# A change to a kernel

A Trainium2 kernel in raw Bass. Each change is traced through the code before it is run; then its result is given, and at the end why.

## The inputs

From the reference program:

~~~python
D_MODEL = 1024
BATCH = 1
SEQ = 256
DEPTH = 2
CHUNK = 64
EPS = 1e-6
ROPE_BASE = 10000.0
RET_HEADS = 4
RET_DIM = 128
RET_VDIM = 128
ATT_HEADS = 8
ATT_DIM = 64
ATT_LEFT_CHUNKS = 8
REL_CLIP = 128
REL_SIZE = CHUNK - 1 + REL_CLIP + 1
SB_HEADS = 16
SB_DIM = 64
SB_BLOCK = 128
N_EXPERTS = 16
N_GROUPS = 4
TOP_K = 2
D_EXPERT = 512
N_EVEN = (DEPTH + 1) // 2
N_ODD = DEPTH // 2
RET_W = RET_HEADS * RET_DIM
RET_VW = RET_HEADS * RET_VDIM
ATT_W = ATT_HEADS * ATT_DIM
EVEN_IN = 2 * RET_W + 2 * RET_VW + 3 * ATT_W
EVEN_MIX = RET_VW + ATT_W
EVEN_SPLITS = (RET_W, 2 * RET_W, 2 * RET_W + RET_VW, 2 * RET_W + 2 * RET_VW,
               2 * RET_W + 2 * RET_VW + ATT_W, 2 * RET_W + 2 * RET_VW + 2 * ATT_W)
SB_W = SB_HEADS * SB_DIM
ODD_IN = 3 * SB_W
HEAD_DIM = 64
N_A_LAYERS = DEPTH // 2
N_B_LAYERS = DEPTH - N_A_LAYERS
MEM_LEN = 256
MEM_HEADS = 4
MEM_W = MEM_HEADS * HEAD_DIM
RWKV_HEADS = (D_MODEL - MEM_W) // HEAD_DIM
RWKV_W = RWKV_HEADS * HEAD_DIM
BLOCK = 128
def setup_inputs(seed=0):
    out = dict(first_inputs(seed))
    for name, value in second_inputs(seed + 1).items():
        if name != "x":
            out[name + "_2"] = value
    return out
def setup_inputs(seed=0):
    import zlib
    import numpy as np
    out = dict(_drawn_inputs(seed))
    spreads = {}
    factors = {'att_q_norm_g': 8.0,
     'att_k_norm_g': 3.64,
     'ffn_pre_norm_2': 4.765,
     'mix_norm_2': 3.517,
     'ffn_post_norm_2': 5.769,
     'mem_norm_2': 8.0,
     'mem_q_norm_2': 8.0,
     'mem_k_norm_2': 8.0,
     'a_w_up_2': 5.368,
     'a_a0_2': 3.176,
     'a_kk_scale_2': 64.0,
     'a_k_a_2': 6.016,
     'a_lnx_g_2': 52.633,
     'a_lnx_b_2': 64.0,
     'b_q_norm_2': 8.0,
     'kv_norm_2': 22.355,
     'kv_k_norm_2': 21.697,
     'rel_bias_2': 17.36}
    for name, (base, spread) in spreads.items():
        noise = np.random.default_rng([zlib.crc32(name.encode()), seed]).standard_normal(out[name].shape)
        drawn = base * np.exp(spread * noise) if base else spread * noise
        out[name] = __import__('jax').numpy.asarray(drawn.astype(out[name].dtype))
    for name, factor in factors.items():
        out[name] = (out[name] * factor).astype(out[name].dtype)
    return out
~~~

## The kernel

This version passes the check below. Parts that the changes do not touch are left out, as marked.

~~~python
from contextlib import ExitStack
import math
import numpy as np
import concourse.bass as bass
from concourse import mybir
F32 = mybir.dt.float32
F32R = mybir.dt.float32r
BF16 = mybir.dt.bfloat16
U32 = mybir.dt.uint32
I32 = mybir.dt.int32
ALU = mybir.AluOpType
ACT = mybir.ActivationFunctionType
AX = mybir.AxisListType
P = 128
T = 256
NT = T // P
D = 1024
KD = D // P
# ... lines 19 to 21 left out
RAW, EXTRA = 3, 3
PIECE = 2048
# ... lines 24 to 30 left out
NE = 16
# ... lines 32 to 41 stand in the diff
    + [("down", FFN_CHUNKS - 1)]
# ... lines 43 to 47 left out
ADA_ROWS = [(0, 1), (2,), (3, 4), (5,)]
ADA_ORDER = [(s, i, t, j) for s, js in enumerate(ADA_ROWS) for t in range(KD) for i, j in enumerate(js)]
ADA_ENDS = [sum(KD * len(js) for js in ADA_ROWS[:s + 1]) for s in range(len(ADA_ROWS))]
# ... lines 51 to 55 left out
def constants():
# ... lines 57 to 63 stand in the diff
    keep = np.concatenate([
# ... lines 65 to 104 left out
class Plan:
    def __init__(self):
        self.pieces = []
        self.held = [None] * (RAW + EXTRA)
        self.loads = [0] * (RAW + EXTRA)
        self.slot = 0
        self.ada_order = []
        self.gemms = {}
# ... lines 113 to 122 stand in the diff
            self.slot = (s + 1) % RAW
    def rwkv(self):
        self.pieces.append(dict(kind="rwkv", what=0, slot=0, after=[self.held[0], self.held[1]], landed=0))
        self.held[0] = self.held[1] = ("rwkv_over", 1)
        self.slot = 2
# ... lines 128 to 130 left out
    def gemm(self, name, width, deep=KD, feat=(), between=()):
        g = dict(base=self.gemm_chunks, n=-(-width // 512), width=width, pieces=[], parts=[], split=self.split, deep=deep)
        between = list(between)
        for c in range(g["n"]):
# ... lines 135 to 137 left out
            parts = [(lo, cols, k0, ks) for lo in range(0, w, cols) for k0 in range(0, deep, ks)]
# ... lines 139 to 152 left out
    def swiglu(self, name, n):
        first = len(self.pieces)
        self.swi[name] = dict(base=self.swi_chunks, n=n, first=first, no=len(self.ffn), split=self.split,
                              pieces=list(range(first, first + 3 * n)))
        for kind, c in FFN_ORDER:
            self.split += 1
# ... lines 159 to 186 stand in the diff
    p = Plan()
    for row in range(KD):
# ... lines 189 to 198 stand in the diff
    p.gemm("a_out", D)
# ... lines 200 to 206 left out
PL = plan()
STAGES = {**PL.gemms, **PL.swi}
NORMS = ["n_mem", "n_even", "n_moe0", "n_odd", "n_moe1", "n_pre0", "n_mix0", "n_post0", "n_kv", "n_mix1", "n_post1"]
SHIFTED = ["n_even", "n_moe0", "n_odd", "n_moe1"]
# ... lines 211 to 216 left out
HT, XN, PROJ, ROWS, WORK = 0, 2048, 4096, 11264, 15360
POOL = 24576
X_STEPS = {"even_out": "resid", "moe0": "halves", "odd_out": "resid", "moe1": "halves", "pre0": "tokens",
           "a_out": "resid", "post0": "tokens", "pre1": "tokens", "b_out": "resid", "post1": "tokens"}
X_PIECES = {"resid": 2, "halves": 3, "tokens": 3}
X_BASE = {nm: sum(X_PIECES[k] for k in list(X_STEPS.values())[:i]) for i, nm in enumerate(X_STEPS)}
X_NEW = {nm: i + 1 for i, nm in enumerate(X_STEPS)}
NORM_OF = {"n_moe0": "even_out", "n_odd": "moe0", "n_moe1": "odd_out", "n_pre0": "moe1", "n_mix0": "pre0",
# ... lines 225 to 229 left out
    src = NORM_OF[nm]
    kind, at, new = X_STEPS[src], X_BASE[src], ("x_new", X_NEW[src])
# ... lines 232 to 245 left out
JOB_BASE = {"att": 0, "mem0": 8, "mem1": 12, "dil": 16}
def build(nc, a, out):
    ctx = ExitStack()
    with ctx:
# ... lines 250 to 252 left out
        def sem(name):
            if name not in sems:
                sems[name] = ctx.enter_context(nc.semaphore(name))
            return sems[name]
        scratch_bias = nc.dram_tensor("bias_rows", [20, 512], F32, kind="Internal").ap()
# ... lines 258 to 260 left out
        w_lo = sb("w_lo", [P, RAW, PIECE], F32R)
        h_both = sb("h_both", [P, 2, KD, T], F32R)
        h_hi, h_lo = h_both[:, 0], h_both[:, 1]
# ... lines 264 to 279 left out
        psum = ctx.enter_context(nc.psum_tensor("psum", [P, 8, 512], F32))
        def bank(b, n=1):
            return psum[:, b, :] if n == 1 else psum[:, b:b + n, :].rearrange("p b n -> p (b n)")
        def view(off, *dims):
            n = int(np.prod(dims))
            v = pool[:, off:off + n]
            if len(dims) == 2:
                return v.rearrange("p (a b) -> p a b", a=dims[0])
            if len(dims) == 3:
                return v.rearrange("p (a b c) -> p a b c", a=dims[0], b=dims[1])
            return v
# ... lines 291 to 295 left out
        ident = K["ident"]
# ... lines 297 to 300 left out
        grow = [[view(ROWS + 2048 * l + 1024 * j, D) for j in range(2)] for l in range(2)]
        def piece(n):
            s = PL.pieces[n]["slot"]
            return ring[:, s * PIECE:(s + 1) * PIECE] if s < RAW else view(PROJ + PIECE * (s - RAW), PIECE)
# ... lines 305 to 345 left out
        for nm, first, last in (("n_pre0", 4, 3), ("n_post0", 4, None), ("n_post1", 4, None), ("n_odd", None, 3), ("n_mix0", None, 3),
                                ("n_mix1", None, 3)):
# ... lines 348 to 388 left out
        comb_b = view(WORK, 4, T)
# ... lines 390 to 397 stand in the diff
        hid = [view(WORK + 4096, 2, HC), view(WORK + 4608, 2, HC)]
        comb_t = view(WORK + 5120, T)[0:NE, :]
# ... lines 400 to 427 left out
        gate = view(HT, NT, 768)
# ... lines 429 to 433 left out
        turn = pool[:, ROWS + 1536:ROWS + 3840].rearrange("p (w c n) -> p w c n", w=2, c=3)
# ... lines 435 to 541 left out
        def _(sp):
# ... lines 543 to 555 left out
            def static_piece(n):
# ... lines 557 to 570 left out
                elif kind == "rwkv":
                    for m, (o, src) in enumerate((
# ... lines 573 to 575 left out
                        rows = rwkv_par[64:P] if m == 1 else rwkv_par[0:src.shape[0]]
# ... lines 577 to 580 left out
            def moe(name):
                m, layer = PL.swi[name], int(name[-1])
                sp.wait_ge(sem("order"), layer + 1)
                group = [sp.value_load(order_i[0:1, 0:1], min_val=0, max_val=3)]
                for n in range(m["first"], m["first"] + 6 * NE):
                    if n == m["first"] + 3:
                        group += [sp.value_load(order_i[0:1, r:r + 1], min_val=0, max_val=3) for r in range(1, 4)]
                    pc = PL.pieces[n]
                    kind, (_, c, half) = pc["kind"], pc["what"]
# ... lines 590 to 596 stand in the diff
                    else:
                        w = a[{"egate": "exp_w_gate", "eup": "exp_w_up"}[kind]][layer, 4 * group[1 + c // 4] + c % 4]
                        load(n, w.rearrange("(k p) n -> p k n", p=P)[:, 4 * half:4 * half + 4, :], 4)
            n = 0
            while n < len(PL.pieces):
                kind, what = PL.pieces[n]["kind"], PL.pieces[n]["what"]
# ... lines 603 to 716 left out
            pl.wait_ge(sem("w_used"), PL.done_at[PL.gemms["b_q"]["base"]])
# ... lines 718 to 724 left out
        def flat(v):
            return v if len(v.shape) == 2 else v.rearrange("p a b -> p (a b)")
# ... lines 727 to 761 left out
        def _(pe):
# ... lines 763 to 835 left out
                        pe.wait_ge(sem("w_lo"), g["split"] + n + 1)
# ... lines 837 to 860 left out
                        m.then_inc(sem("w_used"), 1)
# ... lines 862 to 869 left out
                    pe.wait_ge(sem("w_lo"), U0 + n + 1)
# ... lines 871 to 886 left out
                    m.then_inc(sem("w_used"), 1)
                def down(c):
                    n, end = FFN_AT["down", c], c == FFN_CHUNKS - 1
                    pe.wait_ge(sem("w_lo"), U0 + n + 1)
# ... lines 891 to 903 left out
                    m.then_inc(sem("w_used"), 1)
# ... lines 905 to 945 left out
                            pe.wait_ge(sem("mod_rows_in"), 1)
# ... lines 947 to 990 left out
            def gate_row_1(s, b):
                pe.wait_ge(sem("ada1_used"), ADA_ENDS[s])
                pe.wait_ge(sem("ada_b_in"), 64 if s == 1 else 96)
                for h in range(2):
                    m = pe.matmul(bank(b + h), K["ones"], ada_sums[s][:, 512 * h:512 * h + 512], start=True, stop=True)
                m.then_inc(sem("mod_rows"), 1)
# ... lines 997 to 1118 left out
            def moe(nm):
# ... lines 1120 to 1128 left out
                        pe.wait_ge(sem("w_lo"), U0 + n + 1)
# ... lines 1130 to 1137 left out
                        pe.wait_ge(sem("w_lo"), U0 + 1)
# ... lines 1139 to 1142 left out
                        m.then_inc(sem("w_used"), 1)
# ... lines 1144 to 1150 left out
                    m.then_inc(sem("w_used"), 1)
                def wide_down(c):
                    n = at["down", c, 0]
                    pe.wait_ge(sem("w_lo"), U0 + n + 1)
                    pe.wait_ge(sem("hid_ready"), G0 + c + 2)
                    if layer == 0 and c == 0:
                        pe.wait_ge(sem("mod_rows_in"), 2)
                    wh, wl = halves(n, D)
                    hh, hl = hid_hi[:, c % 2], hid_lo[:, c % 2]
                    for f in range(2):
                        for t in range(NT):
                            ts = slice(P * t, P * t + P)
                            for h in range(2):
                                o, hs = bank(2 * t + h), slice(512 * h, 512 * h + 512)
                                last = c == WIDE - 1 and f == 1
                                pe.matmul(o, hh[:, f, ts], wh[:, f, hs], start=c == 0 and f == 0, stop=False)
# ... lines 1167 to 1177 stand in the diff
                    m.then_inc(sem("gathered"), 1)
                pe.wait_ge(sem("h_split_lo"), SPLIT_BASE["n_" + nm] + 4)
# ... lines 1180 to 1191 stand in the diff
                    for t in range(NT):
                        m = pe.matmul(bank(7)[:, T + 4 * r:T + 4 * r + 4], sel[:, t, P * r:P * r + P],
                                      comb_tok[:, NE * t + 4 * r + 4:NE * t + 4 * r + 8], start=t == 0, stop=t == NT - 1)
# ... lines 1195 to 1219 stand in the diff
                        pe.wait_ge(sem("hid_ready"), G0 + i + 1)
                    for half in range(2):
                        n = at[kind, e, half]
                        pe.wait_ge(sem("w_lo"), U0 + n + 1)
# ... lines 1224 to 1230 left out
                        m.then_inc(sem("w_used"), 1)
                def turn(e):
                    pe.wait_ge(sem("weighted"), SPARSE * layer + e + 1)
                    if e == 0:
                        pe.wait_ge(sem("wide_in"), layer + 1)
                    else:
                        pe.wait_ge(sem("hid_ready"), G0 + WIDE + e + 1)
                    for f in range(4):
# ... lines 1239 to 1248 stand in the diff
                        wh, wl = halves(n, D)
                        for f in range(2):
# ... lines 1251 to 1257 stand in the diff
                                m = pe.matmul(o, hl, wh[:, f, hs], start=False, stop=last)
# ... lines 1259 to 1271 stand in the diff
                        turn(e - 1)
                    expert_up("eup", e)
                    if e > 0:
                        expert_down(e - 1)
# ... lines 1276 to 1295 stand in the diff
            moe("moe0")
            norm("n_odd")
            def scores(s):
# ... lines 1299 to 1302 left out
                for j in range(NT):
                    for e in range(2):
                        rows, cols = slice(64 * e, 64 * e + 64), slice(P * j, T)
# ... lines 1306 to 1650 left out
        def _(act):
            done = [0]
            def step(ins):
                done[0] += 1
                ins.then_inc(sem("act_step"), 1)
                act.wait_ge(sem("act_step"), done[0])
# ... lines 1657 to 1748 left out
                        act.wait_ge(sem("w_used"), PL.done_at[G])
# ... lines 1750 to 1804 left out
                act.wait_ge(sem(f"landed{pc['slot']}"), pc["landed"] + 64 * turn)
                if not isinstance(n, int) or s["split"] + n > 2:
                    act.wait_ge(sem("w_used"), s["split"] + n - 2)
# ... lines 1808 to 1822 left out
                    act.wait_ge(sem("w_used"), U0 + FFN_AT[kind, c] + 1)
# ... lines 1824 to 1867 left out
            def row_moved(n, b):
                act.wait_ge(sem("mod_rows"), n)
                act.activation(grow[1][n - 3], bank(b, 2), ACT.Copy).then_inc(sem("mod_rows_in"), 1)
# ... lines 1871 to 1904 left out
                    act.activation(grow[0][0], bank(6, 2), ACT.Copy).then_inc(sem("mod_rows_in"), 1)
# ... lines 1906 to 1918 left out
            def router(layer):
                act.wait_ge(sem("router_ps"), layer + 1)
                act.activation(rt_sc, bank(4)[:, 0:2 * NE], ACT.Sigmoid).then_inc(sem("router_sig"), 1)
                if layer == 0:
# ... lines 1923 to 1934 stand in the diff
                    gain, shift = NGAIN[norm_nm][:, k:k + 1], NSHIFT[norm_nm][:, k:k + 1]
# ... lines 1936 to 1945 stand in the diff
                    if c == 0:
                        split(3)
                        act.wait_ge(sem("sel_T_ps"), 2 * layer + 1)
# ... lines 1949 to 1968 stand in the diff
                    act.activation(flat(hid_hi[:, e % 2]), bank(2), ACT.Copy).then_inc(sem("hid_round"), 1)
                slots(0)
                slots(1)
                for e in range(SPARSE):
# ... lines 1973 to 1980 stand in the diff
                    act.wait_ge(sem("hid_ready"), G0 + WIDE + min(e, 1))
# ... lines 1982 to 1988 stand in the diff
            router(0)
            moe("moe0", "n_moe0")
# ... lines 1991 to 2164 left out
        def _(dve):
            done = [0]
            def step(ins):
                done[0] += 1
                ins.then_inc(sem("dve_step"), 1)
                dve.wait_ge(sem("dve_step"), done[0])
# ... lines 2171 to 2246 left out
                        dve.wait_ge(sem("w_used"), PL.done_at[G])
# ... lines 2248 to 2282 left out
                                    dve.wait_ge(sem("w_used"), PL.done_at[G])
# ... lines 2284 to 2366 left out
                dve.tensor_tensor(w_lo[:, slot, :], piece(s["pieces"][r]), w_hi[:, slot, :].bitcast(F32),
                                  ALU.subtract).then_inc(sem("w_lo"), 1)
# ... lines 2369 to 2423 left out
                        dve.wait_ge(sem("w_used"), U0 + 3 * FFN_CHUNKS)
# ... lines 2425 to 2441 left out
                dve.wait_ge(sem(f"landed{PL.pieces[no]['slot']}"), PL.pieces[no]["landed"])
# ... lines 2443 to 2449 left out
            def ada_part(n):
                s, i, t, j = ADA_ORDER[n]
                buf = ADA_BUF[n]
                dve.wait_ge(sem(f"ada1_landed{buf}"), ADA_LANDED[n])
                part = ada_sums[s][:, D * i:D * i + D]
                if t > 0:
                    dve.wait_ge(sem("ada1_used"), n + 1 - len(ADA_ROWS[s]))
                elif len(ADA_ROWS[s]) == 1:
                    dve.wait_ge(sem("ada_b_in"), 64 if s == 1 else 96)
                if t == 0 and len(ADA_ROWS[s]) == 2:
                    dve.tensor_scalar(part, ada_in(n), csilu[:, 0:1], None, ALU.mult).then_inc(sem("ada1_used"), 1)
                else:
                    dve.scalar_tensor_tensor(out=part, in0=ada_in(n), scalar=csilu[:, t:t + 1], in1=part,
                                             op0=ALU.mult, op1=ALU.add).then_inc(sem("ada1_used"), 1)
# ... lines 2464 to 2547 left out
            dve.wait_ge(sem("mod_rows_in"), 1)
# ... lines 2549 to 2557 left out
            def router(layer):
# ... lines 2559 to 2601 left out
                dve.tensor_copy(order_i[:, :], order_f).then_inc(sem("order"), 1)
# ... lines 2603 to 2614 left out
                place, place_own, place_tok = small[:, 256:264], small[:, 264:272], small[:, 272:274]
# ... lines 2616 to 2624 left out
                dve.tensor_copy(comb_t, bank(5)[0:NE, 0:T]).then_inc(sem("comb_T"), 1)
                step(dve.tensor_tensor(place[:, 4:8], place[:, 4:8], sums[:, 0:4], ALU.add))
                step(dve.tensor_tensor(place_own, place, gpick, ALU.mult))
# ... lines 2628 to 2647 stand in the diff
                    dve.wait_ge(sem("w_used"), U0 + at["up", c, 0] + 1)
                    h = hid[c % 2]
# ... lines 2650 to 2656 stand in the diff
                    dve.tensor_copy(flat(hid_hi[:, c % 2]), flat(h)).then_inc(sem("hid_round"), 1)
# ... lines 2658 to 2660 left out
                def gathered(k):
                    dve.wait_ge(sem("gathered"), 8 * layer + k + 1)
                    gain, shift = NGAIN[norm_nm][:, k:k + 1], NSHIFT[norm_nm][:, k:k + 1]
                    dve.tensor_scalar(slots_a[:, k, :], bank(7)[:, 0:T], gain, shift, ALU.mult, ALU.add)
                    dve.tensor_scalar(slots_b[:, k, :], bank(7)[:, T:T + P], gain, shift, ALU.mult, ALU.add)\
                       .then_inc(sem("side_dve"), 1)
# ... lines 2667 to 2674 stand in the diff
                    split(n)
                    if n > 0:
                        ada_parts(0, n - 1)
# ... lines 2678 to 2698 stand in the diff
                        split(n + 5)
# ... lines 2700 to 2703 left out
                def turned(e):
                    i = WIDE + e
                    dve.wait_ge(sem("hid_round"), G0 + i + 1)
                    dve.tensor_tensor(flat(hid_lo[:, e % 2]), bank(2), flat(hid_hi[:, e % 2]).bitcast(F32), ALU.subtract)\
# ... lines 2708 to 2714 stand in the diff
                    dve.wait_ge(sem("scatter_ps"), 8 * layer + u + 1)
                    dve.tensor_tensor(x[:, t, cols], x[:, t, cols], bank((0, 1, 3, 0)[u]), ALU.add)\
                       .then_inc(sem("scattered"), 1)
                for e in range(SPARSE):
# ... lines 2719 to 2721 left out
                    if e == 0:
                        if layer == 1:
                            dve.wait_ge(sem("mod_rows_in"), 4)
                        dve.wait_ge(sem("w_used"), U0 + at["down", WIDE - 1, 0] + 1)
# ... lines 2726 to 2728 left out
                    if e == 3:
                        dve.wait_ge(sem("wide_in"), layer + 1)
                        for t in range(NT):
                            step(dve.tensor_tensor(x[:, t, :], x[:, t, :], y_slots[t], ALU.add))
                    if layer == 0 and e == MOD_AT + 1:
# ... lines 2734 to 2742 stand in the diff
                    split(n + 5)
                    dve.wait_ge(sem("silu_done"), G0 + WIDE + e + 2)
# ... lines 2745 to 2764 stand in the diff
                    for t in range(NT):
                        dve.wait_ge(sem("scatter_ps"), 8 * layer + 2 * h + t + 5)
# ... lines 2767 to 2812 left out
            dve.wait_ge(sem("mod_rows_in"), 3)
# ... lines 2814 to 3023 left out
~~~

## The check

Each version is built for the chip and then run in the instruction-level simulator with its race detector on. The run must end, and the outputs must be finite and agree with the reference within bounds. A version can fail by a data race, a semaphore race, a deadlock, NaN or inf, wrong values, a read of memory that it has not written, or a refusal by the build. The simulator fills memory that was never written with NaN and refuses most reads of bytes that still belong to an earlier tile.

## Change 1, to the kernel above

~~~diff
--- before.py
+++ after.py
@@ -32,10 +32,16 @@
 DFF = 2816
 HC = 256
 WIDE = 2 * 512 // HC * 2
-SPARSE = 12
+SPARSE = 8
 MOE_STEPS = WIDE + SPARSE
+MOE_SPLIT = 3 * WIDE + 6 * SPARSE
+PAIR_FROM = 3
+PAIR_ORDER = [(kind, q, j) for kind, q in (("pgate", 0), ("pup", 0), ("pgate", 1), ("pup", 1), ("pdown", 0), ("pdown", 1))
+              for j in range(4)]
+PAIR_AFTER = {("up", 3): 3, ("down", 2): 2, ("gate", 4): 2, ("up", 4): 1, ("gate", 5): 2, ("up", 5): 2, ("down", 4): 2,
+              ("gate", 6): 2, ("down", 5): 3, ("gate", 7): 3, ("up", 7): 2}
 MOD_AT = 1
-ROW_AT = 6
+ROW_AT = 3
 FFN_CHUNKS = DFF // HC
 BESIDE = 3
 FFN_ORDER = [("gate", 0), ("up", 0)] + [p for c in range(1, FFN_CHUNKS) for p in (("gate", c), ("up", c), ("down", c - 1))]\
@@ -57,7 +63,7 @@
     f = np.float32
     i = np.arange(P)
     rank, member = np.repeat(np.arange(4), 4), np.tile(np.arange(4), 4)
-    route = np.repeat(np.concatenate([np.arange(P), rank, member]).reshape(1, -1), P, 0).astype(f)
+    route = np.repeat(np.concatenate([np.arange(P), rank, member, np.arange(P) % 64]).reshape(1, -1), P, 0).astype(f)
     jj, tt = i[:, None], i[None, :]
     lower = np.array([[float(j < e) for j in range(4)] for e in range(4)]).reshape(1, 16)
     centred = np.eye(P) - ((i[:, None] // 64) == (i[None, :] // 64)) / 64.0
@@ -113,10 +119,10 @@
         self.done_at = []
         self.swi = {}
         self.ffn = []
-        self.gemm_chunks = self.swi_chunks = self.split = 0
-    def add(self, kind, what, free, slot=None):
+        self.gemm_chunks = self.swi_chunks = self.split = self.paired = 0
+    def add(self, kind, what, free, slot=None, parts=1):
         s = self.slot if slot is None else slot
-        self.loads[s] += 1
+        self.loads[s] += parts
         self.pieces.append(dict(kind=kind, what=what, slot=s, after=[self.held[s]], landed=16 * self.loads[s]))
         self.held[s] = free
         if s < RAW:
@@ -159,28 +165,35 @@
             self.add(kind, (name, c), ("w_lo", self.split))
         self.ffn.append(name)
         self.swi_chunks += n
-    def moe(self, name, wide_from):
+    def moe(self, name):
         start = len(self.pieces)
-        m = dict(base=self.swi_chunks, first=start, split=self.split, at={},
-                 pieces=list(range(start, start + 6 * NE)))
-        order = [("gate", 0, 0), ("up", 0, 0)]
+        m = dict(base=self.swi_chunks, first=start, split=self.split, at={}, pieces=[], pairs={})
+        dense = [("gate", 0, 0), ("up", 0, 0)]
         for c in range(1, WIDE):
-            order += [("gate", c, 0), ("up", c, 0), ("down", c - 1, 0)]
-        order.append(("down", WIDE - 1, 0))
+            dense += [("gate", c, 0), ("up", c, 0), ("down", c - 1, 0)]
+        dense.append(("down", WIDE - 1, 0))
+        order, paired = [], 0
+        for kind, c, half in dense:
+            n = PAIR_AFTER.get((kind, c), 0)
+            order += [(kind, c, half)] + PAIR_ORDER[paired:paired + n]
+            paired += n
         for e in range(SPARSE + 1):
             if e < SPARSE:
                 order += [("egate", e, 0), ("egate", e, 1), ("eup", e, 0), ("eup", e, 1)]
             if e > 0:
                 order += [("edown", e - 1, 0), ("edown", e - 1, 1)]
-        wide = order.index(wide_from)
         for n, (kind, c, half) in enumerate(order):
-            m["at"][kind, c, half] = n
-            self.split += 1
-            turn = (n - wide) % (RAW + EXTRA)
-            if n >= wide and turn < EXTRA:
-                self.add(kind, (name, c, half), ("w_lo", self.split), RAW + turn)
+            turn = n % (RAW + EXTRA)
+            slot = RAW + turn if turn < EXTRA else None
+            if kind in ("pgate", "pup", "pdown"):
+                m["pairs"][kind, c, half] = start + n
+                self.paired += 1
+                self.add(kind, (name, c, half), ("pair_used", self.paired), slot, 2)
             else:
-                self.add(kind, (name, c, half), ("w_lo", self.split))
+                m["at"][kind, c, half] = len(m["pieces"])
+                m["pieces"].append(start + n)
+                self.split += 1
+                self.add(kind, (name, c, half), ("w_lo", self.split), slot)
         self.swi[name] = m
         self.swi_chunks += MOE_STEPS
 def plan():
@@ -189,10 +202,10 @@
         p.ada(row, 0)
     p.gemm("even_in", EVEN_W, between=EVEN_ADA)
     p.gemm("even_out", D)
-    p.moe("moe0", ("gate", 0, 0))
+    p.moe("moe0")
     p.gemm("odd_in", ODD_W, feat=range(4))
     p.gemm("odd_out", D)
-    p.moe("moe1", ("gate", 0, 0))
+    p.moe("moe1")
     p.swiglu("pre0", FFN_CHUNKS)
     p.gemm("a_in", A_W, feat=range(5))
     p.rwkv()
@@ -390,8 +403,11 @@
         sel = view(WORK + 1024, NT, 384)
         sel_t = view(WORK + 1792, 3, T)
         small = view(WORK + 2560, 1024)
-        route = view(WORK + 3584, 160)
+        route = view(WORK + 3584, 288)
         slot_no, rank_no, member_no = route[:, 0:P], route[:, P:P + 16], route[:, P + 16:P + 32]
+        pair_no = route[:, P + 32:2 * P + 32]
+        pair_hid, pair_y = view(XN, 512), view(XN, D)
+        pair_hid_t = [view(XN + D, 512), view(XN + D + 512, 512)]
         slots_a, slots_b = view(HT, KD, T), view(PROJ + ADA_W, KD, P)
         y_slots = [view(XN, D), view(XN + D, D), view(WORK, D)]
         up_sum = [hT[:, 0:2, :], hT[:, 2:4, :]]
@@ -590,7 +606,17 @@
                     for e in pc["after"]:
                         if e is not None:
                             sp.wait_ge(sem(e[0]), e[1])
-                    if kind in ("gate", "up", "down"):
+                    if kind in ("pgate", "pup", "pdown"):
+                        w = a[{"pgate": "exp_w_gate", "pup": "exp_w_up", "pdown": "exp_w_down"}[kind]]
+                        dst = piece(n).rearrange("p (k e n) -> p k e n", k=2, e=2)
+                        for e in range(2):
+                            src = w[layer, 4 * group[3] + 2 * c + e]
+                            if kind == "pdown":
+                                src = src[P * half:P * half + P, :].rearrange("p (h n) -> p h n", h=2)
+                            else:
+                                src = src.rearrange("(k p) n -> p k n", p=P)[:, 2 * half:2 * half + 2, :]
+                            sp.dma_start(dst[:, :, e, :], src).then_inc(sem(f"landed{pc['slot']}"), 16)
+                    elif kind in ("gate", "up", "down"):
                         load(n, expert(kind, layer, 4 * group[0] + c // 2, c % 2), 2 if kind == "down" else KD)
                     elif kind == "edown":
                         load(n, expert("down", layer, 4 * group[1 + c // 4] + c % 4, half), 2)
@@ -1167,11 +1193,58 @@
                                 pe.matmul(o, hh[:, f, ts], wl[:, f, hs], start=False, stop=False)
                                 m = pe.matmul(o, hl[:, f, ts], wh[:, f, hs], start=False, stop=last)
                     m.then_inc(sem("w_used"), 1)
+                def pair_piece(kind, q, j):
+                    pc = PL.pieces[m_["pairs"][kind, q, j]]
+                    pe.wait_ge(sem(f"landed{pc['slot']}"), pc["landed"])
+                    return piece(m_["pairs"][kind, q, j]).rearrange("p (k e n) -> p k e n", k=2, e=2)
+                def pair_up(kind, q, j):
+                    if kind == "pgate" and j == 0:
+                        if q == 0:
+                            pe.wait_ge(sem("side_act"), 6 * layer + 6)
+                            pe.wait_ge(sem("side_dve"), 6 * layer + 6)
+                            if layer == 1:
+                                pe.wait_ge(sem("mod_rows_in"), 4)
+                        else:
+                            pe.wait_ge(sem("pair_hid"), 9 * layer + 4)
+                    w, b = pair_piece(kind, q, j), 6 if kind == "pgate" else 7
+                    for i in range(2):
+                        d = 2 * j + i
+                        for e in range(2):
+                            m = pe.matmul(bank(b)[64 * e:64 * e + 64, :], slots_b[:, d, 0:64], w[:, i, e, :],
+                                          start=d == 0, stop=d == KD - 1)
+                    m.then_inc(sem("pair_used"), 1)
+                def pair_turn(q):
+                    pe.wait_ge(sem("pair_hid"), 9 * layer + 4 * q + 2)
+                    for f in range(4):
+                        m = pe.transpose(bank(6)[:, P * f:P * f + P], pair_hid[:, P * f:P * f + P], ident)
+                    m.then_inc(sem("pair_hid"), 1)
+                def pair_down(q, f):
+                    if q == 0 and f == 0:
+                        pe.wait_ge(sem("pair_hid"), 9 * layer + 8)
+                    w = pair_piece("pdown", q, f)
+                    for h in range(2):
+                        for e in range(2):
+                            m = pe.matmul(bank(6 + h)[64 * e:64 * e + 64, :], pair_hid_t[q][:, P * f + 64 * e:P * f + 64 * e + 64],
+                                          w[:, h, e, :], start=q == 0 and f == 0, stop=q == 1 and f == 3)
+                    m.then_inc(sem("pair_used"), 1)
+                def pair_scatter():
+                    pe.wait_ge(sem("pair_hid"), 9 * layer + 9)
+                    for t in range(NT):
+                        for h in range(2):
+                            pe.matmul(bank(2 * t + h), sel_t[:, 2, P * t:P * t + P], pair_y[:, 512 * h:512 * h + 512],
+                                      start=False, stop=False)
+                paired = [0]
+                def pairs_after(kind, c):
+                    for kind_, q, j in PAIR_ORDER[paired[0]:paired[0] + PAIR_AFTER.get((kind, c), 0)]:
+                        if kind_ == "pdown":
+                            pair_down(q, j)
+                        else:
+                            pair_up(kind_, q, j)
+                    paired[0] += PAIR_AFTER.get((kind, c), 0)
                 def gather(k):
-                    side = 8 * layer + k
                     if k == 0:
                         pe.wait_ge(sem("routed"), 2 * layer + 2)
-                    pe.wait_ge(sem("side_act" if k % 2 == 0 else "side_dve"), side // 2 + layer + 1)
+                    pe.wait_ge(sem("side_act" if k % 2 == 0 else "side_dve"), 6 * layer + k // 2 + 2)
                     for t in range(NT):
                         m = pe.matmul(bank(6 + k % 2)[:, 0:384], xn[:, t, P * k:P * k + P], sel[:, t, :],
                                       start=t == 0, stop=t == NT - 1)
@@ -1180,12 +1253,12 @@
                 wide_up("gate", 0)
                 wide_up("up", 0)
                 pe.wait_ge(sem("routed"), 2 * layer + 1)
-                pe.wait_ge(sem("comb_act"), layer + 1)
+                pe.wait_ge(sem("side_act"), 6 * layer + 1)
                 for j in range(4):
                     r, t = j // 2, j % 2
                     m = pe.transpose(bank(6)[:, P * j:P * j + P], sel[:, t, P * r:P * r + P], ident)
                 m.then_inc(sem("sel_T_ps"), 1)
-                pe.wait_ge(sem("comb_dve"), layer + 1)
+                pe.wait_ge(sem("side_dve"), 6 * layer + 1)
                 for t in range(NT):
                     pe.transpose(bank(7)[:, P * t:P * t + P], sel[:, t, 2 * P:3 * P], ident)
                 for r in range(3):
@@ -1195,25 +1268,34 @@
                 m.then_inc(sem("sel_T_ps"), 1)
                 for c in range(1, WIDE):
                     wide_up("gate", c)
+                    if c < PAIR_FROM:
+                        gather(4 * c - 4)
+                        gather(4 * c - 3)
+                    if layer == 1 and c == ROW_AT:
+                        pe.wait_ge(sem("side_act"), 12)
+                        pe.wait_ge(sem("side_dve"), 12)
+                        gate_row_1(3, 6)
+                    pairs_after("gate", c)
                     wide_up("up", c)
+                    if c < PAIR_FROM:
+                        gather(4 * c - 2)
+                        gather(4 * c - 1)
+                    if c == 6:
+                        pair_turn(1)
+                    pairs_after("up", c)
                     wide_down(c - 1)
-                    if c < 5:
-                        gather(2 * c - 2)
-                        gather(2 * c - 1)
-                    if layer == 1 and c == ROW_AT:
-                        pe.wait_ge(sem("side_act"), 10)
-                        pe.wait_ge(sem("side_dve"), 10)
-                        gate_row_1(3, 6)
+                    if c == 4:
+                        pair_turn(0)
+                    pairs_after("down", c - 1)
+                pair_scatter()
                 wide_down(WIDE - 1)
-                def y_bank(r, h):
-                    return bank((6, 0, 6)[r] + h)
                 def expert_up(kind, e):
                     r, i = e // 4, WIDE + e
                     cols = slice(P * (r % 2), P * (r % 2) + P)
                     if kind == "egate":
                         pe.wait_ge(sem("silu_done"), G0 + i + 1)
                         if e % 4 == 0:
-                            pe.wait_ge(sem("slots_split"), 3 * layer + r + 1)
+                            pe.wait_ge(sem("slots_split"), 2 * layer + r + 1)
                     elif e > 0:
                         pe.wait_ge(sem("weighted"), SPARSE * layer + e)
                     else:
@@ -1239,10 +1321,9 @@
                         m = pe.transpose(bank(2)[:, P * f:P * f + P], flat(hid[e % 2])[:, P * f:P * f + P], ident)
                     m.then_inc(sem("hid_turned"), 1)
                 def expert_down(e):
-                    r = e // 4
                     pe.wait_ge(sem("hid_ready"), G0 + WIDE + e + 2)
-                    if e == 8:
-                        pe.wait_ge(sem("y_weighted"), 4 * layer + 1)
+                    if e == 4:
+                        pe.wait_ge(sem("y_weighted"), 3 * layer + 1)
                     for half in range(2):
                         n = at["edown", e, half]
                         pe.wait_ge(sem("w_lo"), U0 + n + 1)
@@ -1251,7 +1332,7 @@
                             hh, hl = (z[:, e % 2].rearrange("p a b -> p (a b)")[:, P * (2 * half + f):P * (2 * half + f) + P]
                                       for z in (hid_hi, hid_lo))
                             for h in range(2):
-                                o, hs = y_bank(r, h), slice(512 * h, 512 * h + 512)
+                                o, hs = bank(6 + h), slice(512 * h, 512 * h + 512)
                                 first, last = e % 4 == 0 and half == 0 and f == 0, e % 4 == 3 and half == 1 and f == 1
                                 pe.matmul(o, hh, wh[:, f, hs], start=first, stop=False)
                                 pe.matmul(o, hh, wl[:, f, hs], start=False, stop=False)
@@ -1259,13 +1340,11 @@
                         m.then_inc(sem("w_used"), 1)
                 def scatter(u):
                     t, h = u // 2, u % 2
-                    pe.wait_ge(sem("y_weighted"), 4 * layer + 2)
+                    pe.wait_ge(sem("y_weighted"), 3 * layer + 1)
                     if u == 3:
                         pe.wait_ge(sem("scattered"), 4 * layer + 1)
-                    for r in range(2):
-                        m = pe.matmul(bank((0, 1, 3, 0)[u]), sel_t[:, r, P * t:P * t + P], y_slots[r][:, 512 * h:512 * h + 512],
-                                      start=r == 0, stop=r == 1)
-                    m.then_inc(sem("scatter_ps"), 1)
+                    pe.matmul(bank((0, 1, 3, 0)[u]), sel_t[:, 0, P * t:P * t + P], y_slots[0][:, 512 * h:512 * h + 512],
+                              start=True, stop=True).then_inc(sem("scatter_ps"), 1)
                 for e in range(SPARSE):
                     expert_up("egate", e)
                     if e > 0:
@@ -1276,20 +1355,20 @@
                     if layer == 0 and e == MOD_AT:
                         pe.wait_ge(sem("wide_in"), 1)
                         modulation_1(0, lambda i: bank(3)[:, i:i + 1], range(2 * KD))
-                    if e == 10:
+                    if e == 6:
                         scatter(0)
                         scatter(1)
-                    if e == 11:
+                    if e == 7:
                         scatter(2)
                         scatter(3)
                 turn(SPARSE - 1)
                 expert_down(SPARSE - 1)
                 for h in range(2):
-                    pe.wait_ge(sem("y_weighted"), 4 * layer + h + 3)
+                    pe.wait_ge(sem("y_weighted"), 3 * layer + h + 2)
                     pe.wait_ge(sem("scattered"), 4 * layer + 4)
                     for t in range(NT):
-                        pe.matmul(bank(2 * h + t), sel_t[:, 2, P * t:P * t + P],
-                                  y_slots[2][:, 512 * h:512 * h + 512], start=True, stop=True)\
+                        pe.matmul(bank(2 * h + t), sel_t[:, 1, P * t:P * t + P],
+                                  y_slots[1][:, 512 * h:512 * h + 512], start=True, stop=True)\
                           .then_inc(sem("scatter_ps"), 1)
             norm("n_moe0")
             router(0)
@@ -1923,12 +2002,12 @@
                     act.wait_ge(sem("mod_rows"), 2)
                     act.activation(grow[0][1], bank(0, 2), ACT.Copy).then_inc(sem("mod_rows_in"), 1)
                 act.wait_ge(sem("comb_ps"), 2 * layer + 1)
-                act.activation(flat(comb_b[:, 0:2, :]), bank(6), ACT.Copy).then_inc(sem("comb_act"), 1)
+                act.activation(flat(comb_b[:, 0:2, :]), bank(6), ACT.Copy).then_inc(sem("side_act"), 1)
             def moe(nm, norm_nm):
                 m_ = PL.swi[nm]
                 G0, U0, at, layer = m_["base"], m_["split"], m_["at"], int(nm[-1])
                 def split(n):
-                    if n < 6 * NE:
+                    if n < MOE_SPLIT:
                         split_piece(nm, n, n)
                 def gathered(k):
                     act.wait_ge(sem("gathered"), 8 * layer + k + 1)
@@ -1936,10 +2015,23 @@
                     act.activation(slots_a[:, k, :], bank(6)[:, 0:T], ACT.Identity, bias=shift, scale=gain)
                     act.activation(slots_b[:, k, :], bank(6)[:, T:T + P], ACT.Identity, bias=shift, scale=gain)\
                        .then_inc(sem("side_act"), 1)
+                def pair_silu(q):
+                    act.wait_ge(sem("pair_used"), 24 * layer + 8 * q + 4)
+                    if q == 1:
+                        act.wait_ge(sem("pair_hid"), 9 * layer + 4)
+                    act.activation(pair_hid, bank(6), ACT.Silu).then_inc(sem("pair_hid"), 1)
+                def pair_turned(q):
+                    act.wait_ge(sem("pair_hid"), 9 * layer + 4 * q + 3)
+                    act.activation(pair_hid_t[q], bank(6), ACT.Copy).then_inc(sem("pair_hid"), 1)
+                def pair_out():
+                    act.wait_ge(sem("pair_used"), 24 * layer + 24)
+                    act.activation(pair_y, bank(6, 2), ACT.Copy).then_inc(sem("pair_hid"), 1)
                 for n in range(3):
                     split(n)
                 for c in range(WIDE):
                     n = at["gate", c, 0]
+                    if c == 4:
+                        pair_silu(0)
                     act.wait_ge(sem("w_used"), U0 + n + 1)
                     act.wait_ge(sem("hid_ready"), max(G0 + c, 1))
                     act.activation(flat(hid[c % 2]), bank(4), ACT.Silu).then_inc(sem("silu_done"), 1)
@@ -1949,20 +2041,29 @@
                         act.activation(flat(sel_t[:, 0:2, :]), bank(6), ACT.Copy).then_inc(sem("side_act"), 1)
                         split(4)
                     else:
+                        if c < PAIR_FROM:
+                            gathered(4 * c - 4)
                         split(n + 3)
+                        if layer == 1 and c == ROW_AT:
+                            row_moved(4, 6)
+                        if c == 6:
+                            pair_turned(1)
                         split(n + 4)
-                        if 1 < c < 6:
-                            gathered(2 * c - 4)
+                        if c < PAIR_FROM:
+                            gathered(4 * c - 2)
+                        if c == 5:
+                            pair_silu(1)
+                        if c == 7:
+                            pair_out()
                         split(n + 5)
-                        if layer == 1 and c == ROW_AT + 1:
-                            row_moved(4, 6)
+                        if c == 4:
+                            pair_turned(0)
                 def slots(r):
-                    if r != 1:
-                        act.wait_ge(sem("w_used"), U0 + at[("up", WIDE - 1, 0) if r == 0 else ("eup", 3, 1)] + 1)
-                        act.wait_ge(sem("side_act"), 5 * layer + 5)
-                        act.wait_ge(sem("side_dve"), 5 * layer + 5)
-                    src = slots_b if r == 2 else slots_a[:, :, P * r:P * r + P]
-                    act.activation(h_hi[:, :, P * (r % 2):P * (r % 2) + P], src, ACT.Copy)\
+                    if r == 0:
+                        act.wait_ge(sem("w_used"), U0 + at["up", WIDE - 1, 0] + 1)
+                        act.wait_ge(sem("side_act"), 6 * layer + 6)
+                        act.wait_ge(sem("side_dve"), 6 * layer + 6)
+                    act.activation(h_hi[:, :, P * r:P * r + P], slots_a[:, :, P * r:P * r + P], ACT.Copy)\
                        .then_inc(sem("slots_split_hi"), 1)
                 def turned(e):
                     act.wait_ge(sem("hid_turned"), SPARSE * layer + e + 1)
@@ -1973,8 +2074,6 @@
                     n = at["egate", e, 0]
                     split(n + 2)
                     split(n + 3)
-                    if e == 5:
-                        slots(2)
                     if e > 0:
                         turned(e - 1)
                     act.wait_ge(sem("w_used"), U0 + n + 2)
@@ -1982,7 +2081,7 @@
                     if e > 1:
                         act.wait_ge(sem("hid_turned"), SPARSE * layer + e - 1)
                     act.activation(flat(hid[e % 2]), bank(4), ACT.Silu).then_inc(sem("silu_done"), 1)
-                    for j in range(n + 4, at["egate", e + 1, 0] + 2 if e + 1 < SPARSE else 6 * NE):
+                    for j in range(n + 4, at["egate", e + 1, 0] + 2 if e + 1 < SPARSE else MOE_SPLIT):
                         split(j)
                 turned(SPARSE - 1)
             norm("n_moe0")
@@ -2628,20 +2727,20 @@
                 step(dve.tensor_reduce(place_tok, place_own.rearrange("p (t g) -> p t g", t=NT), AX.X, ALU.add))
                 for t in range(NT):
                     for r in range(3):
-                        m = dve.tensor_scalar(sel[:, t, P * r:P * r + P], slot_no, place_tok[:, t:t + 1],
+                        m = dve.tensor_scalar(sel[:, t, P * r:P * r + P], pair_no if r == 2 else slot_no, place_tok[:, t:t + 1],
                                               has_rank[:, 4 * t + r + 1:4 * t + r + 2], ALU.is_equal, ALU.mult)
                 m.then_inc(sem("routed"), 1)
                 for t in range(NT):
                     m = dve.tensor_scalar(xn[:, t, :], x[:, t, :], rstd[:, t:t + 1], None, ALU.mult)
                 m.then_inc(sem("routed"), 1)
                 dve.wait_ge(sem("comb_ps"), 2 * layer + 2)
-                dve.tensor_copy(flat(comb_b[:, 2:4, :]), bank(7)).then_inc(sem("comb_dve"), 1)
-            comb_slots = small[:, 288:300]
+                dve.tensor_copy(flat(comb_b[:, 2:4, :]), bank(7)).then_inc(sem("side_dve"), 1)
+            comb_slots, comb_pairs = small[:, 288:300], small[:, 300:302]
             def moe(nm, norm_nm, then):
                 m_ = PL.swi[nm]
                 G0, U0, at, layer = m_["base"], m_["split"], m_["at"], int(nm[-1])
                 def split(n):
-                    if n < 6 * NE:
+                    if n < MOE_SPLIT:
                         split_piece(nm, n, n)
                 def product(c):
                     dve.wait_ge(sem("silu_done"), G0 + c + 2)
@@ -2650,7 +2749,7 @@
                     dve.tensor_tensor(flat(h), flat(h), bank(5), ALU.mult).then_inc(sem("hid_part"), 1)
                     dve.wait_ge(sem("hid_part"), 2 * WIDE * layer + 2 * c + 1)
                     if c == 0:
-                        dve.wait_ge(sem("comb_act"), layer + 1)
+                        dve.wait_ge(sem("side_act"), 6 * layer + 1)
                     dve.tensor_tensor(h[:, :, :], h[:, :, :], bc(comb_b[:, c // 2, :].unsqueeze(1), [P, 2, T]), ALU.mult)\
                        .then_inc(sem("hid_part"), 1)
                     dve.wait_ge(sem("hid_part"), 2 * WIDE * layer + 2 * c + 2)
@@ -2667,8 +2766,8 @@
                 def ada_parts(c, i):
                     if layer == 0:
                         ada_part(3 * c + i)
-                    elif 0 < c <= KD // 2 and i < 2:
-                        ada_part(ADA_ENDS[2] + 2 * c - 2 + i)
+                    elif 0 <= 3 * c + i - 1 < KD:
+                        ada_part(ADA_ENDS[2] + 3 * c + i - 1)
                 if layer == 0:
                     dve.wait_ge(sem("mod_rows_in"), 2)
                 for n in range(4):
@@ -2678,21 +2777,35 @@
                 product(0)
                 dve.wait_ge(sem("sel_T_ps"), 2 * layer + 2)
                 dve.tensor_copy(sel_t[:, 2, :], bank(7)[:, 0:T])
-                dve.tensor_copy(comb_slots, bank(7)[:, T:T + 12]).then_inc(sem("side_dve"), 1)
+                step(dve.tensor_copy(comb_slots, bank(7)[:, T:T + 12]))
+                for e in range(2):
+                    rows = slice(64 * e, 64 * e + 64)
+                    m = dve.tensor_copy(comb_pairs[rows, :], comb_slots[rows, 8 + e:12:2])
+                m.then_inc(sem("side_dve"), 1)
                 split(4)
                 def slots(r):
-                    dve.wait_ge(sem("slots_split_hi"), 3 * layer + r + 1)
-                    cols = slice(P * (r % 2), P * (r % 2) + P)
-                    src = slots_b if r == 2 else slots_a[:, :, cols]
-                    dve.tensor_tensor(h_lo[:, :, cols], src, h_hi[:, :, cols].bitcast(F32), ALU.subtract)\
+                    dve.wait_ge(sem("slots_split_hi"), 2 * layer + r + 1)
+                    cols = slice(P * r, P * r + P)
+                    dve.tensor_tensor(h_lo[:, :, cols], slots_a[:, :, cols], h_hi[:, :, cols].bitcast(F32), ALU.subtract)\
                        .then_inc(sem("slots_split"), 1)
+                def pair_product(q):
+                    dve.wait_ge(sem("pair_used"), 24 * layer + 8 * q + 8)
+                    dve.wait_ge(sem("pair_hid"), 9 * layer + 4 * q + 1)
+                    dve.scalar_tensor_tensor(out=pair_hid, in0=pair_hid, scalar=comb_pairs[:, q:q + 1], in1=bank(7),
+                                             op0=ALU.mult, op1=ALU.mult).then_inc(sem("pair_hid"), 1)
                 for c in range(1, WIDE):
                     n = at["gate", c, 0]
+                    if c < PAIR_FROM:
+                        gathered(4 * c - 3)
                     split(n + 3)
                     ada_parts(c, 0)
+                    if c == 6:
+                        pair_product(1)
                     product(c)
-                    if 1 < c < 6:
-                        gathered(2 * c - 3)
+                    if c == 4:
+                        pair_product(0)
+                    if c < PAIR_FROM:
+                        gathered(4 * c - 1)
                     split(n + 4)
                     ada_parts(c, 1)
                     if c < WIDE - 1:
@@ -2708,7 +2821,7 @@
                        .then_inc(sem("hid_ready"), 1)
                 def group_done(r):
                     dve.wait_ge(sem("w_used"), U0 + at["edown", 4 * r + 3, 1] + 1)
-                    dve.tensor_tensor(y_slots[r], bank((6, 0)[r], 2), grow[layer][1], ALU.mult)\
+                    dve.tensor_tensor(y_slots[r], bank(6, 2), grow[layer][1], ALU.mult)\
                        .then_inc(sem("y_weighted"), 1)
                 def scattered(u):
                     t, cols = u // 2, slice(512 * (u % 2), 512 * (u % 2) + 512)
@@ -2734,9 +2847,6 @@
                         mod_cols(1, (0,), 3)
                     if e == 5:
                         group_done(0)
-                        slots(2)
-                    if e == 9:
-                        group_done(1)
                     if e > 0:
                         turned(e - 1)
                     split(n + 4)
@@ -2745,20 +2855,20 @@
                     dve.wait_ge(sem("w_used"), U0 + at["eup", e, 1] + 1)
                     dve.scalar_tensor_tensor(out=flat(hid[e % 2]), in0=flat(hid[e % 2]), scalar=comb_slots[:, e:e + 1],
                                              in1=bank(5), op0=ALU.mult, op1=ALU.mult).then_inc(sem("weighted"), 1)
-                    for j in range(n + 6, at["egate", e + 1, 0] + 2 if e + 1 < SPARSE else 6 * NE):
+                    for j in range(n + 6, at["egate", e + 1, 0] + 2 if e + 1 < SPARSE else MOE_SPLIT):
                         split(j)
-                    if e == 10:
+                    if e == 6:
                         scattered(0)
                         scattered(1)
-                    if e == 11:
+                    if e == 7:
                         scattered(2)
                         scattered(3)
                 turned(SPARSE - 1)
                 split_piece(then, 0, 0)
-                dve.wait_ge(sem("w_used"), U0 + 6 * NE)
+                dve.wait_ge(sem("w_used"), U0 + MOE_SPLIT)
                 for h in range(2):
                     cols = slice(512 * h, 512 * h + 512)
-                    dve.tensor_tensor(y_slots[2][:, cols], bank(6 + h), grow[layer][1][:, cols], ALU.mult)\
+                    dve.tensor_tensor(y_slots[1][:, cols], bank(6 + h), grow[layer][1][:, cols], ALU.mult)\
                        .then_inc(sem("y_weighted"), 1)
                 for h in range(2):
                     cols = slice(512 * h, 512 * h + 512)
~~~

### Trace

1. Hunks in diff order.
 - SPARSE 12→8, MOE_SPLIT = 24+48 = 72, PAIR_ORDER, PAIR_AFTER, ROW_AT 6→3.
 - `route` constant gains 128 columns (`arange % 64`).
 - `Plan.add` gets `parts`; `pair_used` becomes a release semaphore. `Plan.moe` interleaves 24 pair pieces, and `pieces`/`at` index only split pieces.
 - Views: `route` 288 wide, `pair_no`, `pair_hid`, `pair_y`, `pair_hid_t` in XN.
 - SP: two DMAs per pair piece on `landed{slot}`.
 - PE: pair_up/turn/down/scatter on banks 6, 7 and 0-3; gathers moved to c=1,2; gate_row_1 at c=3; two expert ranks in place of three.
 - ACT: `side_act` replaces `comb_act`; pair_silu/turned/out; row_moved at c=3.
 - DVE: `comb_pairs`, pair_product, faster `ada_parts`, group changes.

2. Counts. WIDE = 8. The PAIR_AFTER values 3+2+2+1+2+2+2+2+3+3+2 give 24. Dense 24 + pairs 24 + sparse 48 = 96, so SP's `range(first, first + 6 * NE)` covers all. PIECE 2048 = 2·2·512. `route` ends at WORK+3872, below `hid` at WORK+4096.

3. Does the 64-slot layout compute the right thing? Column i of `sel` rank 2 picks place i % 64, so rows i and i+64 hold one token. `comb_slots[rows, 8+e:12:2]` gives members e and 2+e, matching the SP source `4 * group[3] + 2 * c + e`. Group ranked last of four holds at most 64 of 256 tokens if a token picks one group, as the single `place_tok` suggests. `sel_t[:, 2]` adds both halves.

4. Do the two e-groups in one bank clear each other? Outputs are partitions 0-63 and 64-127, disjoint quadrants. The Trainium skill's PSUM page states that `first_mm` clears bank × written quadrants, so the start at d==0 for each e is independent. `pair_scatter` has start=False onto banks opened by c==0 of wide_down, which is what it needs.

5. Side counts. `side_act` per layer: router 1, sel_t 1, gathered 0,2,4,6 = 6. `side_dve`: router 1, comb_pairs 1, gathered 1,3,5,7 = 6. Gather k waits 6·layer + k//2 + 2: k=0 needs 2, k=2 needs 3 (gathered(0)), k=6 needs 5 (gathered(4)). Each bank is evacuated before reuse.

6. `pair_hid` has three incrementing engines. Silu 1, product 2 (waits 1), turn 3 (waits 2), turned 4 (waits 3), silu 5 (waits 4), 6, 7, 8 likewise, pair_out 9 (waits pair_used 24, issued after PE waited for 8). Every increment is chained, so no wait is met by a different one.

7. XN reuse: `pair_hid` overwrites `xn`. pair_silu(0) waits pair_used 4, and PE issues those matmuls after gather(7); matmuls complete in program order, so `xn` is finished with.

8. Now the piece order, since SP waits inline for each slot's release. Positions: g0 0, u0 1, g1 2, u1 3, d0 4, g2 5, u2 6, d1 7, g3 8, u3 9, pgate q0 j0-2 at 10-12, d2 13, pgate j3 14, pup j0 15, g4 16. Split indices: g3 = 8, u3 = 9, d2 = 10, g4 = 11, u4 = 12, d3 = 13.

9. Slots. `turn = n % 6`; turns 3,4,5 use the rotating ring. Ring positions run 9, 10, 11, 15, 16, 17, so position 16 takes the slot of position 10, three ring pieces earlier. `after=[self.held[s]]` for position 16 is therefore `("pair_used", ...)` of pgate q0 j0: value 1 in layer 0, 25 in layer 1.

10. Layer 0, ACT at c=3: n = 8, `split(n + 3)` = split(11) = g4, which waits for position 16 to land. SP needs pair_used 1. PE reaches pair_up("pgate",0,0) after up3, needing side counts of 6, which ACT and DVE gave at c=2. It proceeds. Later trips also run: split(13) needs position 15 used, after wide_down(2), whose inputs are ready. At c=6 split(22) = d6 at position 46 needs position 40 (pd0 j3), behind gate7, whose split(20) and silu(6) are done. Layer 0 closes.

11. Layer 1 adds two things. PE at c=3 runs `gate_row_1(3, 6)` into banks 6 and 7, then up3, then the pair. pair_up at q=0, j=0 has:
 `if layer == 1: pe.wait_ge(sem("mod_rows_in"), 4)`.
 Who makes the fourth increment? Printed ones are `grow[0][0]`, `grow[0][1]`, and `row_moved(n, b)`, which fills `grow[1][n - 3]` for n = 3 and 4. The fourth is `row_moved(4, 6)`.

12. Where does ACT issue it? In the else-branch:
 `split(n + 3)`
 `if layer == 1 and c == ROW_AT: row_moved(4, 6)`.
 At c=3 split(11) stands ahead. Its first printed wait is `act.wait_ge(sem(f"landed{pc['slot']}"), pc["landed"] + 64 * turn)` on position 16. That load stands in SP behind pair_used 25, which only pgate j0's last matmul supplies, and PE holds that matmul for mod_rows_in 4.

13. Can anything break the ring? Could ACT have split g4 earlier? At c=2, n=5, it does 8, 9, 10 only. Could PE give pair_used 25 otherwise? Layer 0 gives exactly 24. Could position 16 have another slot? The six-period holds whatever `self.slot` is at the start. ACT → SP → PE → ACT is closed, on every schedule. Layer 0 escapes only because the mod_rows_in wait is absent there.

14. Remaining places. `ada_parts` in layer 1 does indices 0..7 by c=2, supposing the unprinted `ada_parts(c, 2)` call that layer 0 needs too; so gate_row_1's ADA_ENDS[3] = 48 is met. y_weighted is 3 per layer, matching the waits 3·layer+1..3. slots_split is 2 per layer. The SP advance after a MoE block and the ada loads are left out.

15. Ranking: values, banks and semaphore chains hold in the printed lines. The cycle at layer 1, c = 3 is certain and comes before any output, so the run is expected to stop there with ACT waiting on `landed`, SP on `pair_used` 25 and PE on `mod_rows_in` 4.

Verdict before the run: it deadlocks (chance of passing: 4 in 100).

### Result

The version deadlocked.

~~~text
DeadlockException: Deadlock detected!
simulate(): machine quiescent with 6 timeline(s) still parked — deadlock:
  Core 0: ACT waits for SP, SP waits for PE, PE waits for ACT.
  Core 0: ACT is stuck at I-15648 (EventSemaphore, just before kernel.py:1887): landed2 (Sem102) is 688 and must be >= 704. SP I-774 (DMACopy, kernel.py:571) would add 16, but comes 1 instruction after I-20491, where SP is stuck; 68 more instructions would add to it.
  Core 0: SP is stuck at I-20491 (FusedRegOps, just before kernel.py:571): pair_used (Sem109) is 24 and must be >= 25. PE I-5909 (Matmult, kernel.py:1213) would add 1, but comes 4 instructions after I-5905, where PE is stuck; 23 more instructions would add to it.
  Core 0: PE is stuck at I-5905 (EventSemaphore, just before kernel.py:1213): mod_rows_in (Sem159) is 3 and must be >= 4. ACT I-15651 (Activation, kernel.py:1949) would add 1, but comes 2 instructions after I-15648, where ACT is stuck.
  Core 0: DVE is stuck at I-18578 (TensorTensor, kernel.py:2466): w_split_hi (Sem175) is 117 and must be >= 118. ACT I-15649 (Activation, kernel.py:1887) would add 1, but comes 1 instruction after I-15648, where ACT is stuck; 219 more instructions would add to it.
  Core 0: PL is stuck at I-1608 (EventSemaphore, just before kernel.py:737): x_new (Sem112) is 3 and must be >= 4. DVE I-18825 (TensorTensor, kernel.py:2877) would add 1, but comes 133 instructions after I-18578, where DVE is stuck; 6 more instructions would add to it.
~~~

## Trying a fix

Steps 11 to 13 found it: ACT holds at `landed2` 688 of 704 in `split(n + 3)`, SP at `pair_used` 24 of 25, PE at `mod_rows_in` 3 of 4, whose increment, `row_moved(4, 6)`, stands behind that split. The repair must issue `row_moved` first; the PE wait guards bank 6 and stays.

~~~diff
--- before.py
+++ after.py
@@ -2044,7 +2044,7 @@
                         if c < PAIR_FROM:
                             gathered(4 * c - 4)
-                        split(n + 3)
                         if layer == 1 and c == ROW_AT:
                             row_moved(4, 6)
+                        split(n + 3)
                         if c == 6:
                             pair_turned(1)
~~~

PE had passed `gate_row_1(3, 6)` while ACT was still held in split(11), so `mod_rows` 4 does not need that split and `row_moved` can run first. Then PE issues the pair matmuls, SP loads g4 and ACT splits it. No count changes. The remaining risk is code first reached after this point: the rest of layer 1, the piece slots of `pre0`, and the earlier write of `grow[1][1]`. Layer 0 ran the same pair order, which weighs against a second fault there. Chance of passing: 87 in 100.

The patched version passed the check.

The pass confirms that `row_moved(4, 6)` needs nothing from split(11), and that the rest of layer 1 and `pre0` hide no second fault in the simulator; the patched version was not run on a chip. The patch cures the cycle by reordering two ACT steps and adds no wait. Split(11) now stands behind `mod_rows` 4.

## Why change 1 failed

The deciding rule comes from the code and the message: each engine's waits block in program order.

Before the change `split(n + 3)` also preceded `row_moved`, but the MoE ring slots were released by `w_lo`, and in the printed lines of layer 1 nothing that frees the slot of a dense piece waited for `mod_rows_in` 4.

The Trainium skill's page on debugging hangs lists unsatisfiable waits as a cause, so a chip would hang too (not run).

The trace in hindsight. The forecast was right. Steps 8, 9, 11 and 12 decided it. Recounted, the pair total of 24, positions 16, 21 and 46, split indices 11, 13 and 22, and ADA_ENDS[3] = 48 all hold. The pass of the patched version settles, for the simulator, the bank, `pair_hid` and `side_act` doubts of steps 4 to 7. Step 3 supposed one group per token, and step 14 an unprinted `ada_parts(c, 2)` call; both rested on left-out lines. PE stood beyond `gate_row_1(3, 6)` in the failing run, so its `ada1_used` wait had been met, as step 14 expected.

To carry over. When a ring's slots come to be released by a new consumer, list every wait in front of each of that consumer's releases, and check that none needs, directly or through other engines, an increment that is issued only after waiting for a load which that release holds back. Do this for each layer, since one wait here exists only in layer 1.
